# A change to a kernel

A Trainium2 kernel in raw Bass. Each change is traced through the code before it is run; then its result is given, and at the end why.

## The inputs

From the reference program:

~~~python
D_MODEL = 1024
BATCH = 1
SEQ = 128
DEPTH = 2
DEC_BATCH = 1
DEC_SEQ = 512
PAST_LEN = 128
GRID_W = 64
NORM_EPS = 1e-6
D_FF = 4 * D_MODEL
N_EVEN = (DEPTH + 1) // 2
N_ODD = DEPTH // 2
HEAD_DIM = 64
A_HEADS = 8
A_KV_HEADS = 2
A_WIDTH = A_HEADS * HEAD_DIM
A_KV_WIDTH = A_KV_HEADS * HEAD_DIM
Q_BLOCK = 128
ROPE_THETA = 10000.0
ATTN_SCALE = HEAD_DIM ** -0.5
B_HEADS = 8
B_DK = 64
B_DV = 64
B_FDIM = B_HEADS * B_DK
B_VDIM = B_HEADS * B_DV
B_CHUNK = 64
AB_SIZES = (A_WIDTH, A_KV_WIDTH, A_KV_WIDTH, B_FDIM, B_FDIM, B_FDIM, B_VDIM, B_VDIM)
AB_IN = A_WIDTH + 2 * A_KV_WIDTH + 3 * B_FDIM + 2 * B_VDIM
AB_OUT = A_WIDTH + B_VDIM
C_N = 64
C_HEADS = D_MODEL // C_N
DECAY_LORA = 64
AAA_LORA = 64
GATE_LORA = 128
LN_X_EPS = 64e-5
kernel_name = 'hybrid_dit_gqa_hgrn2_rwkv7_step'
~~~

The reference program's inputs, by name, type and shape:

~~~text
x_prompt: float32 [1, 128, 1024]
x_sample: float32 [1, 512, 1024]
cache_attn_k: float32 [1, 1, 128, 2, 64]
cache_attn_v: float32 [1, 1, 128, 2, 64]
state_hgrn_fwd: float32 [1, 1, 8, 64, 64]
state_hgrn_bwd: float32 [1, 1, 8, 64, 64]
state_rwkv_fwd: float32 [1, 1, 16, 64, 64]
state_rwkv_bwd: float32 [1, 1, 16, 64, 64]
c: float32 [1, 1024]
c_ctx: float32 [1024]
ada_w: float32 [2, 1024, 6144]
ada_b: float32 [2, 6144]
norm1_w: float32 [2, 1024]
norm2_w: float32 [2, 1024]
ab_w_in: float32 [1, 1024, 3328]
ab_w_out: float32 [1, 1024, 1024]
attn_q_norm: float32 [1, 64]
attn_k_norm: float32 [1, 64]
hgrn_lb: float32 [2, 512]
hgrn_g_norm: float32 [1, 64]
rwkv_mix: float32 [1, 6, 1024]
rwkv_wr: float32 [1, 1024, 1024]
rwkv_wk: float32 [1, 1024, 1024]
rwkv_wv: float32 [1, 1024, 1024]
rwkv_wo: float32 [1, 1024, 1024]
rwkv_w0: float32 [1, 2, 1024]
rwkv_w1: float32 [1, 2, 1024, 64]
rwkv_w2: float32 [1, 2, 64, 1024]
rwkv_a0: float32 [1, 2, 1024]
rwkv_a1: float32 [1, 2, 1024, 64]
rwkv_a2: float32 [1, 2, 64, 1024]
rwkv_g1: float32 [1, 1024, 128]
rwkv_g2: float32 [1, 128, 1024]
rwkv_k_k: float32 [1, 1024]
rwkv_k_a: float32 [1, 1024]
rwkv_r_k: float32 [1, 16, 64]
rwkv_ln_w: float32 [1, 1024]
rwkv_ln_b: float32 [1, 1024]
mlp_w1: float32 [2, 1024, 4096]
mlp_w2: float32 [2, 4096, 1024]
~~~

## The kernel

This version passes the check below. Parts that the changes do not touch are left out, as marked.

~~~python
from contextlib import ExitStack
import numpy as np
import concourse.bass as bass
from concourse import mybir
F32 = mybir.dt.float32
F32R = mybir.dt.float32r
ALU = mybir.AluOpType
ACT = mybir.ActivationFunctionType
AXX = mybir.AxisListType.X
P = 128
D = 1024
KT = D // P
NS, NP_ = 512, 128
T = NS + NP_
TT_ = T // P
# ... lines 16 to 56 left out
    both = np.stack([np.cos(ang), np.sin(ang)]).astype(np.float32)
    both = np.repeat(both, 2, axis=2)
    both = np.concatenate([both, both], axis=2)
# ... lines 60 to 65 left out
U_MIX = 42
U_S = 50
U_R, U_RK, U_RV, U_MID, U_XI = 16, 24, 32, 40, 43
# ... lines 69 to 84 left out
def program(nc, a, o):
    with ExitStack() as ctx:
# ... lines 87 to 101 left out
        PS = ctx.enter_context(nc.psum_tensor("psum", [P, 8, 512], F32))
        sems = {}
        def S(name):
            if name not in sems:
                sems[name] = ctx.enter_context(nc.semaphore(name))
            return sems[name]
# ... lines 108 to 154 left out
        for l in range(LAYERS):
            if l == 0:
                ada_stage(0)
                w = a["ab_w_in"][0]
                tm = [("tm", 0, t) for t in range(TT_)]
                add_stage("in", [(cols(w, 2304, 512), 8, 512, tm),
                                 (cols(w, 512, 256), 8, 256, [("tmk", 1, t) for t in range(TT_)] + [("cm", 0, U_K)]),
# ... lines 162 to 167 left out
                add_stage("out0", [(cols(a["ab_w_out"][0], 512 * b, 512), 8, 512, cm_tiles(4 * b, 4)) for b in range(2)])
            else:
                bl = [("lora_w1", 8, 128, cm_tiles(U_MID, 1)), ("lora_a1", 8, 128, cm_tiles(U_MID + 1, 1)),
                      (cols(a["rwkv_g1"][0], 0, 128), 8, 128, cm_tiles(U_MID + 2, 1))]
                bl += [(cols(a["rwkv_wv"][0], 512 * b, 512), 8, 512, [("tm", b, t) for t in range(TT_)]) for b in range(2)]
                for u, n in ((U_R, "rwkv_wr"), (U_RK, "rwkv_wk")):
                    bl += [(cols(a[n][0], 512 * b, 512), 8, 512, cm_tiles(u + 4 * b, 4)) for b in range(2)]
                add_stage("proj", bl)
                add_stage("out1", [(cols(a["rwkv_wo"][0], 512 * b, 512), 8, 512, cm_tiles(4 * b, 4)) for b in range(2)])
        first_block, first_tile, tiles_upto, nb, nt = {}, {}, [0], 0, 0
        for name in order:
            first_block[name], first_tile[name] = nb, nt
# ... lines 180 to 184 left out
        def loaded(b):
            if b == first_block["out1"]:
                return S("out1_loaded")
            return S(f"apart_loaded{b % 2}" if apart(b) else f"ring_loaded{b % 2}")
        def slot(b, kt, n):
            s = 28 * T + (b % 2) * SLOT if apart(b) else RING + (b % 2) * SLOT
            if b == first_block["out1"]:
                s = U_XI * T
            return flat(s, kt * n).rearrange("p (k n) -> p k n", k=kt)
        loads = [0, 0]
        loaded_at = {}
        def load_blocks(sp, name, after=lambda i: None, skip=0):
            for i, (w, kt, n, _) in enumerate(stages[name]):
# ... lines 198 to 202 left out
                dst = slot(b, kt, n)
                if w in ("lora_w1", "lora_a1"):
                    src = a["rwkv_w1" if w == "lora_w1" else "rwkv_a1"][0]
                    parts = [(dst[:, :, 64 * d:64 * d + 64], src[d].rearrange("(k p) n -> p k n", p=P)) for d in range(2)]
                else:
                    parts = [(dst, w)]
                for x, y in parts:
                    sp.dma_start(x, y).then_inc(loaded(b), 16)
                after(i)
        per = [0, 0]
        b = 0
        for name in order:
            for blk in stages[name]:
                if apart(b) or b == first_block["out1"]:
                    loaded_at[b] = 16
                else:
                    per[b % 2] += 2 if isinstance(blk[0], str) else 1
                    loaded_at[b] = 16 * per[b % 2]
                b += 1
        def fast_step(n, k, operands):
            wh, wl, xh, xl = operands
            for term, (wx, xx) in enumerate(((wh, xh), (wh, xl), (wl, xh))):
                for g in range(2):
# ... lines 226 to 236 stand in the diff
                b = first_block[name] + i
                pe.wait_ge(loaded(b), loaded_at[b])
                w = slot(b, kt, cn)
                for kind, j, _x in tiles:
# ... lines 241 to 247 stand in the diff
                        if n in fast_of:
                            wh, wl, xh, xl, x0 = fast_operands(name, n)
                            if k == 0:
                                pe.wait_ge(S("fast_low"), fast_of[n] + 1)
                            if x0 is not None:
                                pe.wait_ge(S("fast_x"), x0 + k + 1)
                            last = fast_step(n, k, (wh, wl, xh, xl))
                        elif kind == "cm":
                            lw = w[:, k, 128 * j:128 * j + 128]
                            mm(PS[:, pb, 0:NS], lw, act(i, k)[:, 0:NS], **se)
                            last = mm(PS[:, pb + 1, 0:NP_], lw, act(i, k)[:, NS:T], **se)
                        elif kind == "tm":
                            last = mm(PS[:, pb, 0:cn], act(i, k)[:, 128 * _x:128 * _x + 128], w[:, k, :], **se)
                        else:
                            last = mm(PS[:, pb, 0:128], act(i, k)[:, 128 * _x:128 * _x + 128], w[:, k, 128:256], **se)
                    last.then_inc(S("tile_product"), 1)
                    after(n)
                    n += 1
        def tile_list(name):
            n = first_tile[name]
            for i, (_, kt, cn, tiles) in enumerate(stages[name]):
                for t in tiles:
                    yield n, i, t
                    n += 1
        FAST = ('in', 'out0', 'proj', 'out1')
        fast_of, fast_n, fast_first = {}, [], {}
        for name in FAST:
            fast_first[name] = len(fast_n)
            for n, i, (kind, _j, _x) in tile_list(name):
                if kind == "cm" and stages[name][i][2] > 128:
                    fast_of[n] = len(fast_n)
                    fast_n.append((n, i, _j))
        def rounded(name, offset, k, n):
            return in_arena(name, offset, [P, k, n], F32R)[:, :, :]
        def pieces(name, offsets):
            return [rounded(f"{name}_w{q}", off, KT, P) for q, off in enumerate(offsets)]
        IN_W = pieces("in", (60 * T, 60 * T + 1024))
        IN_T = rounded("in_t", U_S * T, 2, T)
        IN_H, IN_L = rounded("in_h", U_H * T, KT, T), rounded("in_l", 42 * T, KT, T)
# ... lines 287 to 296 stand in the diff
        PROJ_H = [rounded(f"proj_h{q}", (U_XI + 8 * q) * T, KT, T) for q in range(2)]
        PROJ_L = [rounded("proj_l0", U_RK * T, KT, T), rounded("proj_l1", U_H * T, KT, T)]
        fast_x0, x0 = {}, 0
        for name in FAST:
            fast_x0[name] = x0
            x0 += 2 * KT if name == "proj" else KT
        def fast_operands(name, n):
            q = fast_of[n] - fast_first[name]
            x0 = fast_x0[name] if q == 0 else None
            wl = fast_low_in_place(n)
            if name == "in":
                return IN_W[q % 2], wl, lambda k: IN_H[:, k, :], lambda k: IN_L[:, k, :], x0
            if name == "proj":
                half = q // 8
# ... lines 311 to 317 stand in the diff
        def fast_low_in_place(n):
            _n, i, j = fast_n[fast_of[n]]
            name = next(x for x in FAST if first_tile[x] <= n < first_tile[x] + sum(len(b[3]) for b in stages[x]))
            b = first_block[name] + i
            x = LOW_OUT1 if b == first_block["out1"] else (LOW_RING if stages[name][i][2] == 512 else LOW_RING2)[b % 2]
            return x[:, :, 128 * j:128 * j + 128]
        def fast_raw(f):
            n, i, j = fast_n[f]
            name = next(x for x in FAST if first_tile[x] <= n < first_tile[x] + sum(len(b[3]) for b in stages[x]))
            b = first_block[name] + i
            return name, n, b, slot(b, KT, stages[name][i][2])[:, :, 128 * j:128 * j + 128]
# ... lines 329 to 335 stand in the diff
            name, n, _b, raw = fast_raw(f)
            w = fast_operands(name, n)
            dve.wait_ge(S("fast_high"), f + 1)
            V.tensor_tensor(w[1], raw, w[0], ALU.subtract).then_inc(S("fast_low"), 1)
        def tile_at(name, n):
            return next(t for m, _i, t in tile_list(name) if m == n)
        AROW = flat(U_S * T, 1024).rearrange("p (s n) -> p s n", s=2)
        def late(l, b):
            return l == 1 or b >= ADA_FIRST
        LATE = [(0, b) for b in range(ADA_FIRST, 12)] + [(1, b) for b in range(12)]
        AROWS = [AROW, flat((U_S + 12) * T, 1024).rearrange("p (s n) -> p s n", s=2)]
        def ada_bank(l, b):
            return 4 if late(l, b) else 6 + b % 2
        def ada_rows_pe(pe, l, b):
            i = first_block["ada1"] + LATE.index((l, b)) if late(l, b) else first_block["ada0"] + b
            pe.wait_ge(loaded(i), loaded_at[i])
            w = slot(i, 8, 512)
            if late(l, b):
                pe.wait_ge(S("ada_cols"), 12 * l + b)
            elif b >= 2:
# ... lines 356 to 366 left out
        def ada_act(act, l, b):
            act.wait_ge(S("tile_product"), (first_tile["ada1"] + LATE.index((l, b)) if late(l, b) else first_tile["ada0"] + b) + 1)
# ... lines 369 to 481 left out
        WHI = in_arena("weights_high", M_WH, [P, 2, WB], F32R)[:, :, :]
        WLO = in_arena("weights_low", M_WL, [P, 2, WB], F32R)[:, :, :]
# ... lines 484 to 486 left out
        def block_of(w, kt):
            return w.rearrange("p (k n) -> p k n", k=kt)
# ... lines 489 to 534 left out
        def mlp_sp(sp, l):
            for n, (grp, kind, b) in enumerate(BLOCKS):
                g = NBLK * l + n
                if l == 1 and n == 1:
                    sp.wait_ge(S("tile_product"), first_tile["out1"] + 2)
# ... lines 540 to 554 left out
        def mlp_pe(pe, l):
            def up(grp, b):
                g = NBLK * l + 8 * grp + b
                wh, wl = (tiles_of(x, g) for x in (WHI, WLO))
                if grp == 0 and b == 0:
                    pe.wait_ge(S("first_low"), l + 1)
                    for j, k in FIRST_STEPS:
                        if j == 0:
                            pe.wait_ge(S("norm_split"), KT * l + k + 1)
                        elif k == 0:
# ... lines 565 to 574 left out
                for j in range(2):
# ... lines 576 to 580 left out
                    for k in range(KT):
                        for term, (w, x) in enumerate(((wh, NH), (wh, NL), (wl, NH))):
# ... lines 583 to 586 left out
            def down(grp):
                h = 16 * group_n(l, grp)
                for i, q, k0, k1 in WALK:
                    slot_, o = Q_OF[q]
                    bank = bank_of(i, q)
                    if k0 == 0:
# ... lines 593 to 595 left out
                        elif q == 3 and i:
                            pe.wait_ge(S("down_evacuated"), added_n(l, grp, i, 5))
                        elif i == 0:
                            pe.wait_ge(S("up_evacuated"), TILES * l + 8 * grp + (7 if q in (1, 5) else 8))
                        elif i >= 2:
                            pe.wait_ge(S("down_evacuated"), added_n(l, grp, i - 2, 4))
                        elif group_n(l, grp):
# ... lines 603 to 606 left out
                    wh, wl = (slots_of(x)[:, slot_] for x in (WHI, WLO))
                    for k in range(k0, k1):
                        xh, xl = HBH[:, k, o - (o > H_B12), :], HBL[:, k, o, :]
                        for term, (w, x) in enumerate(((wh, xh), (wh, xl), (wl, xh))):
# ... lines 611 to 622 left out
        def up_high(act, l, grp, b):
# ... lines 624 to 627 left out
            elif grp:
# ... lines 629 to 640 left out
        def slot_high(act, l, grp, i, j):
            wait_loaded(act, NBLK * l + 8 * grp + 4 + i)
            if i:
                q = next(q for q, (x, _o) in Q_OF.items() if x == j)
# ... lines 645 to 824 left out
        def in_dve(dve, step):
# ... lines 826 to 830 left out
            f0 = fast_first["in"]
            fast_low(dve, f0)
            dve.wait_ge(S("in_split"), KT)
            dve.wait_ge(S("tile_product"), fast_n[f0][0])
            for k in range(KT):
                V.tensor_copy(IN_H[:, k, :], H[:, k, :]).then_inc(S("fast_x"), 1)
            n0 = first_tile["in"]
            fast_low(dve, f0 + 1)
            for n in range(n0 + 11, n0 + 31):
                i, x = n - n0, tile_at("in", n)[2]
                if i < 30:
                    fast_low(dve, fast_of[n + 1])
                if 11 <= i < 16:
                    qk_norm_dve(dve, i - 11)
                if 13 <= i < 18:
                    qk_rope_dve(dve, step, i - 13)
                if U_F <= x < U_F + 8:
                    dve.wait_ge(S("tile_evacuated"), n + 1)
                    p = (x - U_F) % 4
                    V.tensor_scalar(unit(x), unit(x), LB[:, 5, p:p + 1], LB[:, 4, p:p + 1], ALU.mult, ALU.add)
                elif i >= 23:
                    dve.wait_ge(S("gate_sigmoid"), i - 22)
                    V.tensor_tensor(in_halves(unit(x)), halves(2 * (n % 2)), in_halves(unit(U_S + n % 2)), ALU.mult).then_inc(S("tile_evacuated"), 1)
        def out_x(name, k):
            return unit((U_MIX if name == "out0" else U_R) + k)
# ... lines 856 to 861 stand in the diff
            V.tensor_tensor(OUT_L[int(name[-1])][k], out_x(name, k), OUT_H[int(name[-1])][k], ALU.subtract).then_inc(S("fast_x"), 1)
        OUT_AHEAD = {29 + k: ("x", k) for k in range(6)}
        OUT_AHEAD.update({37: ("w", 0), 38: ("w", 1), 39: ("x", 6)})
        def out_ahead_act(act, n):
            kind, k = OUT_AHEAD.get(n, (None, 0))
            if kind == "x":
                out_high(act, "out1", k)
            elif kind == "w":
                fast_high(act, fast_first["out1"] + k)
        def out_ahead_dve(dve, n):
            kind, k = OUT_AHEAD.get(n - 1, (None, 0))
            if kind == "x":
                out_low(dve, "out1", k)
            elif kind == "w":
                fast_low(dve, fast_first["out1"] + k)
        def residual_dve(dve, name, gate):
# ... lines 878 to 890 stand in the diff
                for half, g, t0, t1 in ((0, 0, 0, HN), (1, 0, HN, NS), (1, 1, NS, T)):
# ... lines 892 to 914 stand in the diff
                    second_tile_high(act, int(name[-1]))
            norm_rms(act, step, i)
        def evac_act(act, name, func, tm_dst, after=lambda n: None, gated=lambda x: False):
            first_gated = first_tile["in"] + 23
            for n, i, (kind, j, x) in tile_list(name):
                act.wait_ge(S("tile_product"), n + 1)
                pb = 2 * (n % 2)
                if gated(x) and kind == "cm":
                    if n - first_gated >= 2:
                        act.wait_ge(S("tile_evacuated"), n - 1)
                    A.activation(in_halves(unit(U_S + n % 2)), halves(pb), ACT.Sigmoid).then_inc(S("gate_sigmoid"), 1)
                    if n + 2 in fast_of and fast_raw(fast_of[n + 2])[0] == name:
                        fast_high(act, fast_of[n + 2])
                    continue
                if n in fast_of:
                    ins = A.activation(in_halves(unit(x)), halves(pb), func(x))
                elif kind == "cm":
                    ins = A.activation(unit(x), pair(pb), func(x))
                else:
                    dst, c = tm_dst(kind, j, x)
                    ins = A.activation(dst, PS[:, pb, 0:c], ACT.Copy)
                ins.then_inc(S("tile_evacuated"), 1)
                if n + 2 in fast_of and fast_raw(fast_of[n + 2])[0] == name:
                    fast_high(act, fast_of[n + 2])
                after(n)
        VA = unit(U_VA).rearrange("p (t c) -> p t c", t=TT_)
# ... lines 941 to 949 left out
        def qk_act(act, step, n):
            i = n - first_tile["in"]
# ... lines 952 to 979 left out
        def qk_pe(pe, n):
            i = n - first_tile["in"]
# ... lines 982 to 1017 left out
        ATT = [(hp, t) for hp in range(4) for t in range(TT_)]
# ... lines 1019 to 1024 left out
        def attn_pe(pe):
# ... lines 1026 to 1042 left out
            def values(m):
                hp, t = ATT[m]
                kt = keys_of(t) // 128
                pe.wait_ge(S("att_pt"), 2 * m + 2)
                if m:
                    pe.wait_ge(S("att_out"), m)
                vc = slice(64 * (hp // 2), 64 * (hp // 2) + 64)
                for j in range(kt):
                    v = VA[:, 4, vc] if t == 4 else (VA[:, j, vc] if j < 4 else CK[:, 1, vc])
                    for h, r in enumerate(HALF):
                        ins = mm(PS[r, 7, 0:128], v, PT[m % 2][:, h, 128 * j:128 * j + 128], start=j == 0, stop=j == kt - 1)
# ... lines 1054 to 1093 left out
        def attn_act(act):
# ... lines 1095 to 1108 left out
            def heads_out(m):
                hp, t = ATT[m]
                act.wait_ge(S("att_values"), m + 1)
                A.activation(unit(U_MIX + hp)[:, 128 * t:128 * t + 128], PS[:, 7, 0:128], ACT.Copy).then_inc(S("att_out"), 1)
# ... lines 1113 to 1127 left out
        VB = unit(U_VB, 4).rearrange("p u t -> p (u t)").rearrange("p (t c) -> p t c", t=TT_)
# ... lines 1129 to 1137 left out
        NH_ = 20
# ... lines 1139 to 1144 left out
        def hgrn_pe(pe):
            def scores(m):
                p, i = divmod(m, 5)
                pe.wait_ge(S("hgrn_staged"), 2 * p + 2)
# ... lines 1149 to 1157 left out
            def turned_keys(m):
# ... lines 1159 to 1165 left out
                ins.then_inc(S("hgrn_turned"), 1)
# ... lines 1167 to 1183 left out
            def outputs(m):
# ... lines 1185 to 1188 left out
                if m:
                    pe.wait_ge(S("hgrn_out"), 2 * m)
# ... lines 1191 to 1203 left out
            def norm(p):
                pe.wait_ge(S("hgrn_o_square"), p + 1)
                pe.wait_ge(S("hgrn_state"), min(5 * p + 8, NH_))
                mm(PS[:, 6, 0:NS], bd64, ON[:, 1, 0:NS])
                mm(PS[:, 7, 0:NP_], bd64, ON[:, 1, NS:T]).then_inc(S("hgrn_o_sum"), 1)
            ada_turn_pe(pe, *LATE[0])
            ada_rows_pe(pe, *LATE[1])
            scores(0)
            turned_keys(0)
            increments(0)
            for m in range(NH_):
                if m + 1 < NH_:
                    scores(m + 1)
                    if (m + 1) % 5:
                        turned_keys(m + 1)
                if ada_turn_of(m) is not None:
                    ada_turn_pe(pe, *ada_turn_of(m))
                outputs(m)
                if m + 1 < NH_ and (m + 1) % 5:
                    increments(m + 1)
                elif m + 1 < NH_:
                    turned_keys(m + 1)
                if m + 2 < NH_:
                    ada_rows_pe(pe, *LATE[m + 2])
                if m + 1 < NH_ and (m + 1) % 5 == 0:
# ... lines 1229 to 1235 stand in the diff
                    f = h_key(p, d)
                    dve.wait_ge(S("hgrn_log"), 2 * p + d + 1)
                    if p and d == 0:
                        dve.wait_ge(S("hgrn_staged"), 2 * p)
                    m = CON[:, C_SCAN:C_SCAN + T] if d == 0 else CON[:, C_SCAN + T:C_SCAN:-1]
                    x = HT[:, d, :] if d == 0 else HT[:, d, ::-1]
                    V.tensor_tensor_scan(EB[:, d, :] if d == 0 else EB[:, d, ::-1], m, x, 0.0,
                                         ALU.mult, ALU.add).then_inc(S("hgrn_cum"), 1)
                    step(V.tensor_scalar(f, f, -1.0, 1.0, ALU.mult, ALU.add))
            def scale(p, *which):
                q = unit(U_QB + p)
                if p >= 2:
                    dve.wait_ge(S("hgrn_out_psum"), 5 * (p - 1))
                for d in which:
                    dve.wait_ge(S("hgrn_decay"), 2 * p + d + 1)
                    V.tensor_copy(HDEC[:, p % 2, d, :], EB[:, d, (63 if d == 0 else 0)::64])
                    V.tensor_tensor(QDS[p % 2][:, d, :], q, EB[:, d, :], ALU.mult)
                    V.tensor_tensor(h_key(p, d), h_key(p, d), HT[:, d, :], ALU.mult).then_inc(S("hgrn_staged"), 1)
                    dve.wait_ge(S("hgrn_staged"), 2 * p + d + 1)
            def mask(m):
                dve.wait_ge(S("hgrn_scores"), m + 1)
# ... lines 1257 to 1281 left out
            def add_up(p):
                dve.wait_ge(S("hgrn_out"), 2 * 5 * (p + 1))
                V.tensor_tensor(ON[:, 0, :], OD[:, 0, :], OD[:, 1, :], ALU.add).then_inc(S("hgrn_o"), 1)
                dve.wait_ge(S("hgrn_o"), p + 1)
            def norm_gate(p):
                dve.wait_ge(S("hgrn_o_rms"), p + 1)
                step(V.scalar_tensor_tensor(ON[:, 0, :], ON[:, 0, :], PC[:, 2, R_GN:R_GN + 1], ON[:, 1, :], ALU.mult, ALU.mult))
                V.tensor_tensor(unit(U_MIX + 4 + p), ON[:, 0, :], unit(U_GB + p), ALU.mult).then_inc(S("hgrn_pair_done"), 1)
                dve.wait_ge(S("hgrn_pair_done"), p + 1)
            cumulate(0, 0, 1)
            ada_cols(dve, *LATE[0])
            scale(0, 0, 1)
            mask(0)
            states(0)
            for m in range(NH_):
                p, i = divmod(m, 5)
                if m + 1 < NH_:
                    mask(m + 1)
                if ada_turn_of(m) is not None:
                    ada_cols(dve, *ada_turn_of(m))
                if i == 0 and p:
                    add_up(p - 1)
                if i == 1 and p < 3:
                    cumulate(p + 1, 0)
                if i == 3 and p < 3:
                    scale(p + 1, 0)
                if m + 1 < NH_:
                    states(m + 1)
                if i == 1 and p < 3:
                    cumulate(p + 1, 1)
                if i == 2 and p:
# ... lines 1313 to 1322 stand in the diff
                if p:
                    act.wait_ge(S("hgrn_staged"), 2 * p)
                for d in range(2):
                    A.activation(HT[:, d, :], h_key(p, d), ACT.Ln).then_inc(S("hgrn_log"), 1)
            def decays(p, *which):
                for d in which:
                    act.wait_ge(S("hgrn_cum"), 2 * p + d + 1)
                    A.activation(HT[:, d, :], EB[:, d, :], ACT.Exp, scale=-1.0)
                    A.activation(EB[:, d, :], EB[:, d, :], ACT.Exp).then_inc(S("hgrn_decay"), 1)
            def key_rows(m):
                act.wait_ge(S("hgrn_turned"), m + 1)
                if m >= 2:
                    act.wait_ge(S("hgrn_ds"), m - 1)
                A.activation(HKT[:, m % 2, :, :].rearrange("p d c -> p (d c)"), PS[:, 2, 0:256], ACT.Copy).then_inc(S("hgrn_key_rows"), 1)
            def out(m):
                p, i = divmod(m, 5)
                act.wait_ge(S("hgrn_out_psum"), m + 1)
                if p:
                    act.wait_ge(S("hgrn_o"), p)
                for d in range(2):
                    t = tile_of(i, d)
                    A.activation(OD[:, d, 128 * t:128 * t + 128], PS[:, 3, 128 * d:128 * d + 128], ACT.Copy).then_inc(S("hgrn_out"), 1)
# ... lines 1345 to 1349 left out
                step(A.activation(ON[:, 1, :], pair(6), ACT.Ln, bias=EPSC[:, 0:1]))
                A.activation(ON[:, 1, :], ON[:, 1, :], ACT.Exp, scale=-0.5).then_inc(S("hgrn_o_rms"), 1)
            logs(0)
            ada_act(act, *LATE[0])
            decays(0, 0)
            decays(0, 1)
            ada_act(act, *LATE[1])
            key_rows(0)
            for m in range(NH_):
                p, i = divmod(m, 5)
                if m + 1 < NH_:
                    key_rows(m + 1)
                if i == 0 and p < 3:
                    logs(p + 1)
                if i == 2 and p < 3:
                    decays(p + 1, 0, 1)
                out(m)
                if m + 2 < NH_:
                    ada_act(act, *LATE[m + 2])
                if i == 0 and p:
# ... lines 1370 to 1377 stand in the diff
                    G.memset(HS[:, q, d, 8, :], 0.0).then_inc(S("hgrn_state_init"), 1)
            pool.wait_ge(S("hgrn_state_init"), 4)
            for p in range(4):
                pool.wait_ge(S("hgrn_staged"), 2 * p + 2)
                if p >= 2:
                    pool.wait_ge(S("hgrn_turned"), 5 * (p - 1))
                for d in range(2):
                    ins = G.tensor_tensor(KE[p % 2][:, d, :].rearrange("p (c x) -> p c x", c=NCH),
                                          h_key(p, d).rearrange("p (c x) -> p c x", c=NCH),
                                          HDEC[:, p % 2, d, :].unsqueeze(2).broadcast_to([P, NCH, 64]), ALU.mult)
                ins.then_inc(S("hgrn_key_end"), 1)
        def hgrn_sp(sp):
            def load(p):
                if p >= 2:
                    sp.wait_ge(S("hgrn_out_psum"), 5 * (p - 1))
                for d, n in enumerate(("state_hgrn_fwd", "state_hgrn_bwd")):
                    sp.dma_start(HS[:, p % 2, d, 0, :], a[n][0, 0, 2 * p:2 * p + 2].rearrange("h k v -> (h k) v"))\
                        .then_inc(S(f"hgrn_state_load{p % 2}"), 16)
            def final(p):
                sp.wait_ge(S("hgrn_state"), 5 * (p + 1))
# ... lines 1398 to 1405 left out
            load_blocks(sp, "out0")
            final(3)
        spans = [[U_H * T, (U_H + 8) * T], [(U_XI + 8) * T, AHEAD], [AHEAD + 1088, ARENA]]
# ... lines 1409 to 1425 left out
        UV = [take(512).rearrange("p (s j v) -> p s j v", s=2, j=4) for _ in range(2)]
        XV = [take(256).rearrange("p (s h v) -> p s h v", s=2, h=2) for _ in range(2)]
        XS = take(128).rearrange("p (d v) -> p d v", d=2)
        S2 = take(128).rearrange("p (d v) -> p d v", d=2)
        YD = [take(T) for _ in range(2)]
        BN = [take(T) for _ in range(2)]
        SWS, BCS, ADS, KKA = (flat((U_XI + 2 * x) * T, 2 * T) for x in range(4))
        SW, BC, AD = ([x[:, 0:T], x[:, T:2 * T]] for x in (SWS, BCS, ADS))
        KKN, (SQ, RT) = flat(AHEAD, T), (KKA[:, 0:T], KKA[:, T:2 * T])
        YS = take(T)
        STL = flat(AHEAD + T, 128).rearrange("p (d k) -> p d k", d=2)
        STO = take(128)
        LW = flat(AHEAD + T + 128, 256).rearrange("p (w c) -> p w c", w=2)
        G2 = take(256).rearrange("p (s c) -> p s c", s=2)
        pe_at = AHEAD + T + 384
        PE_ = flat(pe_at, 40).rearrange("p (s d c) -> p s d c", s=2, d=2)
        QD, A1, A2, DD = blocks4(2), blocks4(2), blocks4(3), blocks4(2)
        QO, TTs = ([blocks4(), blocks4()] for _ in range(2))
        P1, P3, IQ, IQ8, NT, Y1, Y2 = (blocks4() for _ in range(7))
        KB = [take(1024).rearrange("p (h d w x) -> p h d w x", h=2, d=2, w=2) for _ in range(2)]
        BTs = [take(512).rearrange("p (h d w x) -> p h d w x", h=2, d=2, w=2) for _ in range(2)]
        R, K = unit(U_R, 8), unit(U_RK, 8)
        RV = unit(U_RV, 8).rearrange("p u t -> p (u t)").rearrange("p (t c) -> p t c", t=TT_)
# ... lines 1449 to 1451 left out
        def stage_of_block(i):
            return next(s for s, (_, b0, b1) in enumerate(MIXES) if b0 <= i < b1)
        def proj_tiles_upto(s):
            return first_tile["proj"] + sum(len(b[3]) for b in stages["proj"][:MIXES[s][2]])
# ... lines 1456 to 1477 left out
        def mix_split(dve, step, s, k):
# ... lines 1479 to 1482 left out
            V.tensor_copy(PROJ_H[r][:, k, :], x).then_inc(S("fast_x"), 1)
# ... lines 1484 to 1495 left out
        def proj_dve(dve, step, cum, k_max, keys):
# ... lines 1497 to 1499 left out
            f0 = fast_first["proj"]
# ... lines 1501 to 1503 left out
            fast_low(dve, f0)
            fast_low(dve, f0 + 1)
            for k in range(KT):
                mix_dve(dve, step, 5, k)
                mix_split(dve, step, 5, k)
                if k < 6:
                    fast_low(dve, f0 + 2 + k)
            for f in range(f0 + 8, f0 + 16):
                fast_low(dve, f)
                if f == f0 + 12:
                    cum(0, 0)
                    cum(0, 1)
                elif f == f0 + 14:
# ... lines 1517 to 1528 left out
        def tiles2(x, i):
            t0, t1 = tile_of(i, 0), tile_of(i, 1)
            if x.shape[-1] == 2 * T:
                t1 += TT_
# ... lines 1533 to 1537 left out
        def slots2(at, q, i, x0, x1):
            z = [place(q, 2 * tile_of(i, d)) for d in range(2)]
            n = 128 * (NSLOT + z[1] - z[0]) + x1 - x0
            at += 128 * z[0] + x0
# ... lines 1542 to 1550 left out
        PE_ORDER = ("gate", "values", "k_sum", "mean", "B4", ("G", 2), ("s1", -1), ("final", -1), "B5", ("GR", 1), "x0", ("B1", 1), ("A1", 2), "u0",
                    "a", "bonus", "state", "prompt", "s0", ("B2", 1), "w", ("A2", 2), "x1", ("B3", 1), ("BT", 1), "u1", ("A3", 2), ("var", 1))
        DVE_ORDER = ("k_sum", "values", "B4", ("G", 2), ("s1", -1), "B5", "y_sum", "keys3", "keys0", "x0", ("GR", 1), "staging3", "staging1",
# ... lines 1554 to 1557 left out
        POOL_ORDER = (("A2", 1), ("x1", -1), ("G", 2), ("B0", 1), "x0", ("A1", 2))
        def run_iteration(n, order, tasks, side=None, aux={}):
            for entry in order:
# ... lines 1561 to 1569 left out
                elif what in aux:
# ... lines 1571 to 1573 left out
                elif what[0] in "xusy":
# ... lines 1575 to 1592 left out
        def rwkv_pe(pe):
# ... lines 1594 to 1607 left out
            def side(item):
# ... lines 1609 to 1619 left out
                elif kind == "k_sum":
                    pe.wait_ge(S("rwkv_k_square"), q + 1)
                    head_sums(SQ).then_inc(S("rwkv_k_sum"), 1)
                elif kind == "state":
# ... lines 1624 to 1627 left out
                elif kind == "final":
# ... lines 1629 to 1633 left out
                elif kind == "mean":
                    pe.wait_ge(S("rwkv_ysum"), q + 1)
                    head_sums(YS).then_inc(S("rwkv_mean"), 1)
                elif kind == "var":
                    pe.wait_ge(S("rwkv_yc_square"), q + 1)
                    head_sums(SQ2).then_inc(S("rwkv_var"), 1)
                elif kind == "gate":
                    pe.wait_ge(S("rwkv_gate_weights"), 16 * (q + 1))
                    wide(G2[:, q % 2, :], MID[:, 2, :]).then_inc(S("rwkv_gate"), 1)
                elif kind == "bonus":
                    pe.wait_ge(S("rwkv_bonus_raw"), q + 1)
                    head_sums(BN[q % 2]).then_inc(S("rwkv_bonus_psum"), 1)
                elif kind == "values":
                    for t in range(TT_):
# ... lines 1648 to 1760 left out
                for d, h, hh, c in each_dh(n, s):
                    ins = mm(PS[HALF[d], 4 + h, 64:128], TTs[n % 2][HALF[d], h, 0, hh, :], XS[HALF[d], h, :], start=False, stop=True, shared=True)
                ins.then_inc(S("rwkv_u_psum"), 1)
            def walk_s(n, s):
                k = 2 * n + s
                pe.wait_ge(S("rwkv_u"), k + 1)
                for d, h, hh, c in each_dh(n, s):
                    mm(PS[HALF[h], 4 + d, 192 + 64 * hh:256 + 64 * hh], UV[n % 2][:, s, 2 * d + h, :], KB[n % 2][:, h, d, hh, 64:128],
                       start=False, stop=True, shared=True)
                for d, h, hh, c in each_dh(n, s):
                    ins = mm(PS[HALF[h], 4 + d, 128:192], BTs[n % 2][:, h, d, hh, :], UV[n % 2][:, s, 2 * d + h, :],
                             start=False, stop=True, shared=True)
                ins.then_inc(S("rwkv_s_psum"), 1)
            yield side
            tasks = dict(G=gram, A1=squares, A2=fourths, A3=eighths, B1=diagonal, B2=off_diagonal, GR=read_keys,
                         B3=first_block, BT=turn_keys, B4=second_block, B5=third_block)
            tasks.update(x=walk_x, u=walk_u, s=walk_s)
            for n in range(-4, NB + 2):
                run_iteration(n, PE_ORDER, tasks, side)
            steps = iter(range(2 * (KT - 1)))
# ... lines 1781 to 1789 stand in the diff
            def log_exp():
                if tables[0] != "log and exp":
                    log_exp_tables()
                tables[0] = "log and exp"
            def side(item):
                kind, q = item
                if kind in LORA:
                    tables[0] = "sigmoid"
                    if q:
                        act.wait_ge(S("rwkv_bonus_raw"), q)
                        act.wait_ge(S("rwkv_staged"), 5 * q)
                    act.wait_ge(S("rwkv_lora"), 3 * q + LORA.index(kind) + 1)
                    for w in range(2) if kind == "prompt" else ("wa".index(kind),):
                        for d in range(2):
                            col = (R_W0, R_A0)[w] + 8 * d + q
                            bias = PC[:, 1, col:col + 1]
                            if kind == "prompt":
                                ins = A.activation((SW, AD)[w][d][:, NS:T], PS[:, 6 + d, NP_ * w:NP_ * w + NP_], ACT.Sigmoid, bias=bias)
                            else:
                                ins = A.activation((SW, AD)[w][d][:, 0:NS], PS[:, 6 + d, :], ACT.Sigmoid, bias=bias)
                    ins.then_inc(S("rwkv_sig"), 1)
                elif kind == "k_sum":
# ... lines 1812 to 1815 left out
                elif kind == "state":
# ... lines 1817 to 1820 left out
                elif kind == "final":
# ... lines 1822 to 1825 left out
                elif kind == "mean":
                    act.wait_ge(S("rwkv_centred"), q + 1)
                    A.activation(SQ2, K[:, q, :], ACT.Square).then_inc(S("rwkv_yc_square"), 1)
                elif kind == "bonus":
                    act.wait_ge(S("rwkv_bonus_psum"), q + 1)
                    A.activation(BN[q % 2], pair(6), ACT.Copy, scale=64.0).then_inc(S("rwkv_bonus"), 1)
                elif kind == "var":
# ... lines 1833 to 1840 left out
            def decays(q, i):
# ... lines 1842 to 1844 left out
                elif i == 4 and q >= 2:
# ... lines 1846 to 1899 left out
        def rwkv_dve(dve, step):
# ... lines 1901 to 1913 left out
            def keys(q, part):
# ... lines 1915 to 1920 left out
                elif part == 1:
# ... lines 1922 to 1924 left out
                elif part == 2:
# ... lines 1926 to 1981 left out
            def side(item):
# ... lines 1983 to 1985 left out
                elif kind == "mean":
                    dve.wait_ge(S("rwkv_mean"), q + 1)
                    V.tensor_tensor(K[:, q, :], YS, pair(6), ALU.subtract).then_inc(S("rwkv_centred"), 1)
                elif kind == "gate":
                    dve.wait_ge(S("rwkv_gate"), q + 1)
                    V.tensor_tensor(R[:, q, :], K[:, q, :], pair(6), ALU.mult).then_inc(S("rwkv_pair_done"), 1)
                elif kind == "values":
# ... lines 1993 to 2094 left out
        def rwkv_sp(sp):
            for q in range(10):
# ... lines 2097 to 2099 left out
                if q == 8:
                    sp.wait_ge(S("rwkv_staged"), 40)
                    sp.wait_ge(S("rwkv_bonus_raw"), 8)
                    b = first_block["out1"]
                    sp.dma_start(slot(b, KT, 512), stages["out1"][0][0]).then_inc(loaded(b), 16)
# ... lines 2105 to 2115 left out
        XROWS = flat(16 * T, TT_ * D).rearrange("p (t d) -> p t d", t=TT_)
# ... lines 2117 to 2121 left out
        def load_rows(sp):
            rows = [(0, R_ADAB, a["ada_b"].rearrange("l (r p) -> (l r) p", p=P), 96),
# ... lines 2124 to 2136 left out
            for w, r, src, n in rows:
# ... lines 2138 to 2142 left out
        def setup_pe(pe):
            def turn(k):
# ... lines 2145 to 2147 left out
                for t in range(TT_):
# ... lines 2149 to 2203 left out
        def first_rows_pe(pe):
            pe.wait_ge(S("down_evacuated"), added_n(1, HGROUPS - 1, 2, 4))
            for t in range(TT_):
                turn_rows(pe, 0, t)
        def first_rows_act(act):
            for t in range(TT_):
                act.wait_ge(S("rows_turned"), t + 1)
                A.activation(*turned_out(0, t), ACT.Copy).then_inc(S("rows_out"), 1)
        def out_pe(pe):
            pe.wait_ge(S("down_evacuated"), added_n(1, HGROUPS - 1, 3, 4))
            pe.wait_ge(S("rows_out"), 2)
            for t in range(TT_):
                turn_rows(pe, 1, t)
        def out_act(act):
            for t in range(0, TT_, 2):
                act.wait_ge(S("rows_turned"), TT_ + t + 1)
                A.activation(*turned_out(1, t), ACT.Copy).then_inc(S("rows_out"), 1)
        def out_dve(dve):
            for t in range(1, TT_, 2):
                dve.wait_ge(S("rows_turned"), TT_ + t + 1)
                V.tensor_copy(*turned_out(1, t)).then_inc(S("rows_out_second"), 1)
        def out_sp(sp):
            for half in range(2):
                for t in range(TT_):
                    if half == 0:
                        sp.wait_ge(S("rows_out"), t + 1)
                    elif t % 2 == 0:
                        sp.wait_ge(S("rows_out"), TT_ + t // 2 + 1)
# ... lines 2232 to 2235 left out
            sp.wait_ge(S("y_stored"), 32 * TT_)
# ... lines 2237 to 2242 left out
        def _(sp):
# ... lines 2244 to 2260 left out
            load_blocks(sp, "out1", skip=1)
# ... lines 2262 to 2267 left out
        def _(pe):
# ... lines 2269 to 2277 left out
            products(pe, "out0", lambda i, k: unit(U_MIX + k))
# ... lines 2279 to 2284 left out
            rwkv_side = next(rwkv)
# ... lines 2286 to 2289 left out
            next(rwkv)
            stage_end(pe, "pe")
            products(pe, "out1", lambda i, k: unit(U_R + k))
# ... lines 2293 to 2297 left out
        def _(dve):
            step = Steps(dve, "vector_step")
            setup_dve(dve, step)
            for b in range(ADA_FIRST):
                ada_cols(dve, 0, b)
            norm_scale(dve, 0, range(2))
            ada_dve(dve, step, 0, 0, ADA_FIRST)
            stage_end(dve, "dve")
            norm_dve(dve, 0)
            in_dve(dve, step)
            stage_end(dve, "dve")
            attn_dve(dve, step)
            stage_end(dve, "dve")
            hgrn_dve(dve, step)
            stage_end(dve, "dve")
            residual_dve(dve, "out0", 16)
            stage_end(dve, "dve")
            norm_dve(dve, 1)
            mlp_dve(dve, step, 0)
            stage_end(dve, "dve")
            V.tensor_scalar(OMM, PC[:, 1, R_MIX:R_MIX + 48], -1.0, 1.0, ALU.mult, ALU.add).then_inc(S("mix_weights"), 1)
            norm_dve(dve, 2)
            rwkv = rwkv_dve(dve, step)
# ... lines 2321 to 2326 stand in the diff
            norm_dve(dve, 3)
            mlp_dve(dve, step, 1)
            out_dve(dve)
        @block.scalar
        def _(act):
            step = Steps(act, "scalar_step")
            setup_act(act, step)
            for b in range(ADA_FIRST):
                ada_act(act, 0, b)
                if b == 1:
                    act.wait_ge(S("silu_rows"), 1)
                    norm_rms(act, step, 0)
            stage_end(act, "act")
            norm_act(act, step, 0, 0)
            evac_act(act, "in", lambda u: ACT.Sigmoid if U_F <= u < U_F + 8 else ACT.Copy,
                     lambda kind, j, t: (VB[:, t, :], 512) if kind == "tm" else (VA[:, t, :], 128),
                     lambda n: qk_act(act, step, n), lambda x: U_QB <= x < U_QB + 4 or U_GB <= x < U_GB + 4)
            stage_end(act, "act")
            attn_act(act)
            stage_end(act, "act")
            hgrn_act(act, step)
            stage_end(act, "act")
            out_splits_act(act, step, "out0")
            stage_end(act, "act")
            norm_act(act, step, 1, 1)
            mlp_act(act, step, 0)
            stage_end(act, "act")
            norm_act(act, step, 2, 0)
            scale_act(act, 0, KT - 1)
            for k in range(KT):
                scale_act(act, 1, k)
            rwkv = rwkv_act(act, step)
            rwkv_side, rwkv_square = next(rwkv)
            evac_act(act, "proj", lambda u: {U_MID: ACT.Tanh, U_MID + 2: ACT.Sigmoid}.get(u, ACT.Copy),
                     lambda kind, j, t: (RV[:, t, 512 * j:512 * j + 512], 512),
# ... lines 2362 to 2367 stand in the diff
            norm_act(act, step, 3, 1)
            mlp_act(act, step, 1)
            out_act(act)
        @block.gpsimd
        def _(pool):
            step = Steps(pool, "pool_step")
            norm_pool(pool, 0)
            for i in range(2):
                stage_end(pool, "pool")
            attn_pool(pool)
            stage_end(pool, "pool")
            hgrn_pool(pool)
            stage_end(pool, "pool")
            norm_pool(pool, 1)
            stage_end(pool, "pool")
            norm_pool(pool, 2)
            stage_end(pool, "pool")
            stage_end(pool, "pool")
            rwkv_pool(pool, step)
            stage_end(pool, "pool")
# ... lines 2388 to 2397 left out
def kernel(**inputs):
# ... lines 2399 to 2411 left out
    return tuple(r.results[0]["out_" + n] for n, _ in _OUT)
~~~

## The check

Each version is built for the chip and then run in the instruction-level simulator with its race detector on. The run must end, and the outputs must be finite and agree with the reference within bounds. A version can fail by a data race, a semaphore race, a deadlock, NaN or inf, wrong values, a read of memory that it has not written, or a refusal by the build. The simulator fills memory that was never written with NaN and refuses most reads of bytes that still belong to an earlier tile.

## Change 1, to the kernel above

~~~diff
--- before.py
+++ after.py
@@ -226,11 +226,11 @@
                     last = mm(PS[:, 2 * (n % 2) + g, 0:HN], wx[:, k, :], xx(k)[:, HN * g:HN * g + HN],
                               start=k == 0 and term == 0, stop=k == KT - 1 and term == 2)
             return last
-        def out_ahead_pe(pe, i):
-            n, k = first_tile["out1"] + i // (KT - 1), i % (KT - 1)
+        def out_ahead_pe(pe, name, i):
+            n, k = first_tile[name] + i // (KT - 1), i % (KT - 1)
             pe.wait_ge(S("fast_low"), fast_of[n] + 1)
-            pe.wait_ge(S("fast_x"), fast_x0["out1"] + k + 1)
-            fast_step(n, k, fast_operands("out1", n)[0:4])
+            pe.wait_ge(S("fast_x"), fast_x0[name] + k + 1)
+            fast_step(n, k, fast_operands(name, n)[0:4])
         def products(pe, name, act, each=None, after=lambda n: None):
             n = first_tile[name]
             for i, (_, kt, cn, tiles) in enumerate(stages[name]):
@@ -241,7 +241,7 @@
                     pb = 2 * (n % 2)
                     if n - first_tile[name] >= 2:
                         pe.wait_ge(S("tile_evacuated"), n - 1)
-                    for k in range(KT - 1 if name == "out1" and n < first_tile[name] + 2 else 0, kt):
+                    for k in range(KT - 1 if name in ("out0", "out1") and n < first_tile[name] + 2 else 0, kt):
                         if each and (kind, j, _x) == tiles[0]:
                             each(i, k)
                         se = dict(start=k == 0, stop=k == kt - 1)
@@ -287,10 +287,10 @@
         OUT_W = [pieces("mixed0", [16 * T + 1024 * q for q in range(2)]), pieces("mixed1", [8 * T + 1024 * q for q in range(2)])]
         def rows(name, *ats):
             return [rounded(f"{name}{q}{k}", at + T * k, 1, T)[:, 0, :] for q, (at, n) in enumerate(ats) for k in range(n)]
-        OUT_H = [rows("mixed0_high", (16 * T + 2048, KT)), rows("mixed1_high", (U_RK * T, KT))]
-        OUT_L = [rows("mixed0_low", (24 * T + 2048, KT)), rows("mixed1_low", (U_R * T, KT))]
+        OUT_H = [rows("mixed0_high", (20 * T, KT)), rows("mixed1_high", (U_RK * T, KT))]
+        OUT_L = [rows("mixed0_low", (U_MIX * T, KT)), rows("mixed1_low", (U_R * T, KT))]
         AHEAD = 59 * T + 2736
-        AHEAD_W = pieces("ahead1", (40 * T, AHEAD))
+        AHEAD_W = [pieces("ahead0", (30 * T, 38 * T)), pieces("ahead1", (40 * T, AHEAD))]
         PROJ_W = pieces("proj", (59 * T, 59 * T + 1024))
         OMM = flat(59 * T + 2048, 48)
         PROJ_T = rounded("proj_t", 59 * T + 2096, 1, T)
@@ -311,7 +311,7 @@
                 x0 = fast_x0[name] + KT * half if q % 8 == 0 else None
                 return PROJ_W[q % 2], wl, lambda k: PROJ_H[half][:, k, :], lambda k: PROJ_L[half][:, k, :], x0
             l = int(name[-1])
-            return (AHEAD_W if l and q < 2 else OUT_W[l])[q % 2], wl, lambda k: OUT_H[l][k], lambda k: OUT_L[l][k], x0
+            return (AHEAD_W if q < 2 else OUT_W)[l][q % 2], wl, lambda k: OUT_H[l][k], lambda k: OUT_L[l][k], x0
         LOW_RING = [rounded(f"ring_low{q}", RING + SLOT * q, KT, 512) for q in range(2)]
         LOW_RING2 = [rounded(f"ring_low_short{q}", RING + SLOT * q, KT, 256) for q in range(2)]
         LOW_OUT1 = rounded("out1_low", U_XI * T, KT, 512)
@@ -329,7 +329,7 @@
         def fast_high(act, f):
             name, n, b, raw = fast_raw(f)
             act.wait_ge(loaded(b), loaded_at[b])
-            if f - fast_first[name] >= 2:
+            if f - fast_first[name] >= (4 if name in ("out0", "out1") else 2):
                 act.wait_ge(S("tile_product"), fast_n[f - 2][0] + 1)
             A.activation(fast_operands(name, n)[0], raw, ACT.Copy).then_inc(S("fast_high"), 1)
         def fast_low(dve, f):
@@ -856,6 +856,14 @@
         def out_high(act, name, k):
             if name == "out1":
                 act.wait_ge(S("rwkv_pair_done"), k + 1)
+            elif k < 4:
+                act.wait_ge(S("att_out"), TT_ * (k + 1))
+            else:
+                act.wait_ge(S("hgrn_pair_done"), k - 3)
+            if name == "out0" and 2 <= k < 6:
+                act.wait_ge(S("hgrn_staged"), 8)
+            elif name == "out0" and k >= 6:
+                act.wait_ge(S("hgrn_turned"), 5 * (k - 5))
             A.activation(OUT_H[int(name[-1])][k], out_x(name, k), ACT.Copy).then_inc(S("out_high"), 1)
         def out_low(dve, name, k):
             dve.wait_ge(S("out_high"), KT * int(name[-1]) + k + 1)
@@ -878,13 +886,8 @@
             ADA = ADAS[:, int(name[-1]), :, :]
             X = unit(U_X, 8)
             f0 = fast_first[name]
-            if name == "out0":
-                fast_low(dve, f0)
-                for k in range(KT):
-                    out_low(dve, name, k)
-                fast_low(dve, f0 + 1)
-            else:
-                out_low(dve, name, KT - 1)
+            if name == "out1":
+                fast_low(dve, f0 + 2)
             for n, _, (_, j, m) in tile_list(name):
                 dve.wait_ge(S("tile_product"), n + 1)
                 pb = 2 * (n % 2)
@@ -892,23 +895,21 @@
                     x, c0 = X[:, m, t0:t1], t0 - HN * half
                     ins = V.scalar_tensor_tensor(x, PS[:, pb + half, c0:c0 + t1 - t0], ADA[:, gate + m, g:g + 1], x, ALU.mult, ALU.add)
                 ins.then_inc(S("tile_evacuated"), 1)
-                if fast_of[n] + 2 < f0 + 8:
+                if fast_of[n] == f0:
+                    fast_low(dve, f0 + 3)
+                elif f0 + 2 <= fast_of[n] < f0 + 6:
                     fast_low(dve, fast_of[n] + 2)
-                elif fast_of[n] + 2 == f0 + 8:
+                elif fast_of[n] == f0 + 6:
                     mlp_first_block(dve, int(name[-1]))
                     second_tile_low(dve, int(name[-1]))
         def out_splits_act(act, step, name):
             f0 = fast_first[name]
-            if name == "out0":
-                fast_high(act, f0)
-                for k in range(KT):
-                    out_high(act, name, k)
-                fast_high(act, f0 + 1)
-            else:
-                out_high(act, name, KT - 1)
+            if name == "out1":
+                fast_high(act, f0 + 2)
+            fast_high(act, f0 + 3)
             i = 1 + 2 * int(name[-1])
             for k in range(KT):
-                if k < 6:
+                if 2 <= k < 6:
                     fast_high(act, f0 + 2 + k)
                 norm_square(act, i, k, "tile_evacuated", first_tile[name] + k + 1)
                 if k == 6:
@@ -1229,7 +1230,12 @@
                     increments(m + 1)
                 if m % 5 == 1 and m > 1:
                     norm(m // 5 - 1)
+            steps = iter(range(2 * (KT - 1)))
+            for _ in range(2):
+                out_ahead_pe(pe, "out0", next(steps))
             norm(3)
+            for i in steps:
+                out_ahead_pe(pe, "out0", i)
         def hgrn_dve(dve, step):
             def cumulate(p, *which):
                 for d in which:
@@ -1313,10 +1319,17 @@
                     norm_gate(p - 1)
                 if i == 3 and p < 3:
                     scale(p + 1, 1)
+                if m >= 13:
+                    out_low(dve, "out0", m - 13)
+            f0 = fast_first["out0"]
             ada_dve(dve, step, 0, ADA_FIRST, 12)
+            fast_low(dve, f0)
+            add_up(3)
+            fast_low(dve, f0 + 1)
             ada_dve(dve, step, 1, 0, 12)
-            add_up(3)
             norm_gate(3)
+            out_low(dve, "out0", KT - 1)
+            fast_low(dve, f0 + 2)
         def hgrn_act(act, step):
             act.wait_ge(S("kv_stored"), 32)
             def logs(p):
@@ -1370,8 +1383,15 @@
                     square(p - 1)
                 if i == 1 and p:
                     rms(p - 1)
+                if 12 <= m < 19:
+                    out_high(act, "out0", m - 12)
+                if m == 18:
+                    fast_high(act, fast_first["out0"])
+            fast_high(act, fast_first["out0"] + 1)
             square(3)
             rms(3)
+            out_high(act, "out0", KT - 1)
+            fast_high(act, fast_first["out0"] + 2)
         def hgrn_pool(pool):
             for q in range(2):
                 for d in range(2):
@@ -1781,9 +1801,9 @@
             for item in LAST_ASIDE:
                 side(item)
                 for _ in range(2):
-                    out_ahead_pe(pe, next(steps))
+                    out_ahead_pe(pe, "out1", next(steps))
             for i in steps:
-                out_ahead_pe(pe, i)
+                out_ahead_pe(pe, "out1", i)
             yield
         def rwkv_act(act, step):
             tables = [None]
@@ -2321,6 +2341,7 @@
             proj_dve(dve, step, *next(rwkv))
             stage_end(dve, "dve")
             next(rwkv)
+            out_low(dve, "out1", KT - 1)
             stage_end(dve, "dve")
             residual_dve(dve, "out1", 16)
             stage_end(dve, "dve")
@@ -2362,6 +2383,7 @@
                      lambda n: (proj_act(act, n), proj_act_after(rwkv_side, rwkv_square, n)))
             stage_end(act, "act")
             next(rwkv)
+            out_high(act, "out1", KT - 1)
             stage_end(act, "act")
             out_splits_act(act, step, "out1")
             stage_end(act, "act")
~~~

### Trace

1. The hunks, in order.
- `out_ahead_pe` gains a `name`.
- `products` starts out0's first two tiles at k=7.
- `OUT_H[0]` moves to 20T. `OUT_L[0]` moves to `U_MIX * T` = 42T. `AHEAD_W[0]` is new, at 30T and 38T.
- `fast_operands` picks `AHEAD_W` for q<2 in both layers.
- `fast_high` drops the `tile_product` wait for q=2,3 of out0/out1.
- `out_high` gains waits for out0: `att_out`, `hgrn_pair_done`, `hgrn_staged`, `hgrn_turned`.
- For out0, `residual_dve` and `out_splits_act` lose the k=0..7 splits and q=0..2 weights.
- `hgrn_pe` issues two ahead steps before `norm(3)` and twelve after it.
- `hgrn_dve` and `hgrn_act` issue the x splits in the loop and weights around its end.
- The rwkv part passes "out1" and moves its k=7 split before `stage_end`.

2. Counts of splits. ACT issues `out_high` k=0..6 at m=12..18, then k=7 after `rms(3)`. DVE issues `out_low` k=0..6 at m=13..19, then k=7 after `norm_gate(3)`. That is 8 and 8, in order. For layer 1 the k=7 pair is moved and the total stays 8. Weights for out0: ACT does q=0 at m=18, q=1, q=2, then q=3, then 4..7 through `f0 + 2 + k` for k=2..5. DVE does q=0,1,2, then q=3 at tile 0, then 4..7 at tiles 2..5. Both counts reach 8, and the same sequence holds for out1.

3. PE steps. `steps` has 14 entries: tile 0 with k=0..6 and tile 1 with k=0..6. `products` adds k=7 with `stop` at term 2. `start` is at k=0, term 0 only, in two separate banks per tile. By the Trainium skill's PSUM page, the first write clears the bits of its own bank, so the pending sums of the other tile stay intact as long as nobody else starts a group in those banks. `norm(3)` writes banks 6 and 7 only.

4. Does the new order deadlock? ACT at m=14 waits `hgrn_staged` 8. DVE issues `scale(3, 1)` at m=13, and it needs `decays(3, 0, 1)`, issued by ACT at m=12. That is earlier, so it closes. At m=18 ACT waits `hgrn_pair_done` 3. `norm_gate(2)` is at DVE m=17, after ACT's `rms(2)` at m=16 and PE's `norm(2)` at m=16. DVE m=13 waits for ACT's k=0, issued at m=12. After the loop PE waits for `fast_low(f0)`, which comes before `add_up(3)` on DVE, and ACT's `fast_high(f0)` came at m=18. No cycle appears in these lines.

5. The weight buffers. q=2 and q=3 use `OUT_W`, while q=0 and q=1 use `AHEAD_W`, so q=2 overwrites no weight of q=0. For q=4, `tile_product` of q=2 is waited for. The dropped waits close. The low weights are rounded in place over the raw block, after `fast_high` of the same tile, as `fast_low` waits.

6. The x buffers. `OUT_L[0][k]` is the address of `unit(U_MIX + k)`, the minuend itself, elementwise in place, with `out_high` already waited for. `unit(U_MIX + k)` has no other printed reader after that. Whether 20T..28T, 30T and 38T are free at m=12..19 depends on the hgrn layout, whose deciding lines are left out.

7. Which banks do the ahead steps write? `fast_step` writes `PS[:, 2 * (n % 2) + g, 0:HN]`. The number n = `first_tile["out0"]` has to be computed. `tile_product` is counted absolutely, and every earlier stage's tiles come before it. The ada stages give one tile per block: 12 for layer 0 plus 12 for layer 1 = 24, whatever `ADA_FIRST` is. Stage "in": 5 "tm", 5 "tmk" and 1 "cm" make 11. The loop `range(n0 + 11, n0 + 31)` shows 31 in all. This agrees with 3328 columns = 26 blocks of 128, less 4 for VB and 1 for VA = 21 "cm", plus 10. So n = 24 + 31 = 55, which is odd. Tile 0 uses banks 2 and 3; tile 1 (n=56) uses banks 0 and 1.

8. Who else uses banks 2 and 3 at that time? `key_rows(m)` reads `PS[:, 2, 0:256]`. Its last trip, m=19, is issued by ACT in loop trip 18. `increments(19)` consumes those key rows before PE leaves the loop, though the printed part does not show its wait. `out(m)` on ACT reads `PS[:, 3, 128 * d:128 * d + 128]` after `hgrn_out_psum` reaches m+1. For m=19 that is two ACT copies from bank 3, all 128 partitions, ending in `hgrn_out` 40.

9. Does anything order step 0's write to bank 3 behind `out(19)`? PE leaves the loop after `outputs(19)`. Its earlier wait there is `hgrn_out` 2*19 = 38, which covers `out(18)` only. Trip 19 has no `norm`, since 19 % 5 is 4. Then step 0 waits `fast_low` for f0 and `fast_x` x0+1; step 1 needs x0+2.
- `fast_x` x0+1 and x0+2 come from DVE trips 13 and 14.
- `fast_low(dve, f0)` waits `fast_high` f0+1, from ACT at m=18, after `out(18)` and ahead of `out(19)`.
- DVE before it: `out_low` k=6 waits `out_high` 7, again ACT m=18. The ada rows LATE[19] were handled by ACT at m=17.
- The DVE wait for `hgrn_out` 40 is in `add_up(3)`, which the diff places after `fast_low(dve, f0)`.
So neither printed chain passes through `out(19)`. Part of `ada_dve` is not shown, but the ACT work it needs comes before `out(19)` too.

10. The consequence. As soon as `outputs(19)` completes, ACT may read bank 3, columns 0..255, while PE starts k=0 of tile 55 with g=1 into bank 3, columns 0..HN. Both are full-height and in the same bank. The Trainium skill's PSUM page says two engines on one bank and quadrant at once collide, and nothing stalls them. The overwritten columns would also spoil `OD` for the last tile.

11. The remaining twelve steps. `norm(3)` waits `hgrn_o_square` 4, made by `square(3)` from `add_up(3)`'s sum, which waits `hgrn_out` 40. These steps are therefore ordered behind `out(19)`. The masks' reads of the score banks precede `outputs(19)`. Only the first two steps are exposed.

12. Forecast: the counts, weights and waits elsewhere hold on the printed lines. The unordered pair is PE's first ahead step into bank 3 against ACT's `out(19)`. A race detector sees it even if timing happens to separate them. Wrong values would be only a sequel. The remaining doubt is the left-out code around `ada_dve` and the arena layout.

Verdict before the run: it fails with a data race (chance of passing: 27 in 100).

### Result

The version failed with a data race.

~~~text
PsumBankConflict: PSUM bank conflict (core 0): PE WRITE(psum) and the earlier Activation READ(psum) both use PSUM bank 3, partitions 0-31, and nothing orders them: the earlier instruction is Activation instruction #322 and engine PE is only synchronized with Activation instructions through #320.
Prior Instruction I-27144 : ACT Activation out=[dt.float32@arena_49_set+36992:[[49792, 128], [1, 128]]] in=[dt.float32@psum_set+1664:[[4096, 128], [1, 128]], 0, 1, 0] func=ActivationFunctionType.Copy  update:S[hgrn_out]++1
Current Instruction I-3449 :  PE Matmult out=[dt.float32@psum_set+1536:[[4096, 128], [1, 320]]] in=[dt.float32r@mixed0_high00_59_set+320:[[640, 128], [1, 320]], dt.float32r@ahead0_w0_91_set:[[1024, 128], [1, 128]]] start_tensor_calc=True stop_tensor_calc=False tile_size=(128, 128) tile_position=(0, 0) 
~~~

## Trying a fix

Step 9 found this fault. Activation #322 is the `d = 1` copy of `out(19)`, reading bank 3 from column 128 (1664 = 1536 + 128). The Matmult writes bank 3 from 1536, synchronized only through #320. PE itself must wait for `hgrn_out` 40.

~~~diff
--- before.py
+++ after.py
@@ -1232,4 +1232,5 @@
                     norm(m // 5 - 1)
             steps = iter(range(2 * (KT - 1)))
+            pe.wait_ge(S("hgrn_out"), 2 * NH_)
             for _ in range(2):
                 out_ahead_pe(pe, "out0", next(steps))
~~~

`2 * NH_` is 40, the full count of both copies in all 20 trips, so bank 3 is read out before either early step. `out(19)` needs only `outputs(19)`, already issued, and `hgrn_o` 3, so no cycle arises. The order of `norm(3)` and of all splits stays. The remaining risk is a second fault in the reused arena rows at 20T, 30T and 38T, whose layout is not printed. Chance of passing: 82 in 100.

The patched version passed the check.

The run confirms that waiting for both copies of the last trip removes the conflict and brings no deadlock; the patched version was not run on a chip. It cures the fault, and gives up the overlap of the two early steps with `out(19)`. "PE itself must wait" is too strong: `add_up(3)` placed before `fast_low(dve, f0)` would carry the same order to PE through `fast_low`; that was not run.

## Why change 1 failed

The race report requires an order between two engines' accesses to one bank in the same 32 partitions. The Trainium skill's PSUM page adds that such an overlap is a hardware error and can return wrong data, so the fault is real on a chip whenever the two meet in time. A write that came before the copy would also spoil it, since the Matmult writes columns 0 to 319 and the copy reads columns 128 to 255. Before the change no out0 matmul stood in `hgrn_pe`: they came in `products`, and the `fast_low` that the first one waits for came from `residual_dve`, which DVE runs after `add_up(3)` and its wait for `hgrn_out` 40.

The trace in hindsight. The forecast was right. Step 9 decided it, with steps 7 and 8 giving the bank and step 10 naming the pair. The odd tile number of step 7 used the order and count of ada tiles, partly left out; the bank in the message bears out the parity. Step 9's doubt about the unprinted part of `ada_dve` is settled by the limit of the synchronization that the message reports. Steps 6 and 11 rested on left-out lines for the arena, `square` and the mask reads; the pass of the patched version supports them in the simulator only.

To carry over. When matmuls of a later stage are moved up into the tail of an earlier one, compute the bank from the tile's parity and find a wait that covers the last evacuation of that bank. An in-loop wait on the previous trip's count leaves the final trip open.
